# A change to a kernel

A Trainium2 kernel in Tile. Each change is traced through the code before it is run; then its result is given, and at the end why.

## The reference

~~~python
import jax, jax.numpy as jnp
from jax import lax
import numpy as np
D_MODEL = 2048
BATCH = 1
SEQ = 512
DEPTH = 1
D_MIX = D_MODEL
GM_WIDTH = D_MIX // 2
LRU_WIDTH = D_MIX - GM_WIDTH
CHUNK = 128
GM_HEADS = 8
GM_HEAD_DIM = GM_WIDTH // GM_HEADS
LRU_HEADS = 8
LRU_BLOCK = LRU_WIDTH // LRU_HEADS
LRU_CONV = 4
LRU_C = 8.0
FFN_MULT = 3
D_FF = FFN_MULT * D_MODEL
FFN_CONV = 3
IN_COLS = 2 * GM_WIDTH + 2 * LRU_WIDTH
RMS_EPS = 1e-6
LN_EPS = 1e-5
kernel_name = "hymba_style_gmlp_rglru_convffn"
def _rmsnorm(x, g):
    xf = x.astype(jnp.float32)
    y = xf * lax.rsqrt(jnp.mean(xf * xf, axis=-1, keepdims=True) + RMS_EPS)
    return (y * g.astype(jnp.float32)).astype(x.dtype)
def _layernorm(x, g, b):
    xf = x.astype(jnp.float32)
    mu = jnp.mean(xf, axis=-1, keepdims=True)
    xc = xf - mu
    y = xc * lax.rsqrt(jnp.mean(xc * xc, axis=-1, keepdims=True) + LN_EPS)
    return (y * g.astype(jnp.float32) + b.astype(jnp.float32)).astype(x.dtype)
def _causal_dwconv(x, w, b):
    k_width = w.shape[0]
    s = x.shape[1]
    xp = jnp.pad(x, ((0, 0), (k_width - 1, 0), (0, 0)))
    y = b
    for k in range(k_width):
        y = y + xp[:, k:k + s] * w[k]
    return y
def _spatial_gating(z, v_g, v_b, ws, bs):
    u, v = jnp.split(z, 2, axis=-1)
    v = _layernorm(v, v_g, v_b)
    bsz, s, _ = v.shape
    vc = v.reshape(bsz, s // CHUNK, CHUNK, GM_HEADS, GM_HEAD_DIM)
    mask = jnp.tril(jnp.ones((CHUNK, CHUNK), dtype=bool))
    w = jnp.where(mask[None], ws, jnp.zeros((), ws.dtype))
    mixed = jnp.einsum('hts,bcshd->bcthd', w, vc) + bs.T[None, None, :, :, None]
    return u * mixed.reshape(bsz, s, GM_WIDTH)
def _lru_combine(left, right):
    a1, b1 = left
    a2, b2 = right
    return a1 * a2, a2 * b1 + b2
def _rg_lru(x, wa, ba, wx, bx, lam):
    bsz, s, w = x.shape
    xh = x.reshape(bsz, s, LRU_HEADS, LRU_BLOCK)
    r = jax.nn.sigmoid(jnp.einsum('bshi,hij->bshj', xh, wa) + ba).reshape(bsz, s, w)
    i = jax.nn.sigmoid(jnp.einsum('bshi,hij->bshj', xh, wx) + bx).reshape(bsz, s, w)
    log_a = -LRU_C * r.astype(jnp.float32) * jax.nn.softplus(-lam.astype(jnp.float32))
    a = jnp.exp(log_a)
    mult = jnp.sqrt(-jnp.expm1(2.0 * log_a))
    b = mult * (i * x).astype(jnp.float32)
    _, h = lax.associative_scan(_lru_combine, (a, b), axis=1)
    return h.astype(x.dtype)
def setup_inputs(seed: int = 0) -> dict:
    key = jax.random.key(seed)
    ks = jax.random.split(key, 24)
    f32 = jnp.float32
    L = DEPTH
    def nrm(k, shape, scale):
        return jax.random.normal(k, shape, f32) * scale
    x = jax.random.normal(ks[0], (BATCH, SEQ, D_MODEL), f32)
    norm1_g = 1.0 + nrm(ks[1], (L, D_MODEL), 0.05)
    w_in = nrm(ks[2], (L, D_MODEL, IN_COLS), D_MODEL ** -0.5)
    gm_v_g = 1.0 + nrm(ks[3], (L, GM_WIDTH), 0.05)
    gm_v_b = nrm(ks[4], (L, GM_WIDTH), 0.02)
    gm_ws = nrm(ks[5], (L, GM_HEADS, CHUNK, CHUNK), CHUNK ** -0.5)
    gm_bs = 1.0 + nrm(ks[6], (L, GM_HEADS, CHUNK), 0.1)
    lru_conv_w = nrm(ks[7], (L, LRU_CONV, LRU_WIDTH), LRU_CONV ** -0.5)
    lru_conv_b = nrm(ks[8], (L, LRU_WIDTH), 0.02)
    lru_wa = nrm(ks[9], (L, LRU_HEADS, LRU_BLOCK, LRU_BLOCK), LRU_BLOCK ** -0.5)
    lru_ba = nrm(ks[10], (L, LRU_HEADS, LRU_BLOCK), 0.02)
    lru_wx = nrm(ks[11], (L, LRU_HEADS, LRU_BLOCK, LRU_BLOCK), LRU_BLOCK ** -0.5)
    lru_bx = nrm(ks[12], (L, LRU_HEADS, LRU_BLOCK), 0.02)
    a_c = jax.random.uniform(ks[13], (L, LRU_WIDTH), f32, 0.9, 0.999)
    a_base = a_c ** (1.0 / LRU_C)
    lru_lambda = jnp.log(a_base) - jnp.log1p(-a_base)
    gm_out_g = 1.0 + nrm(ks[14], (L, GM_WIDTH), 0.05)
    lru_out_g = 1.0 + nrm(ks[15], (L, LRU_WIDTH), 0.05)
    w_out = nrm(ks[16], (L, D_MIX, D_MODEL), D_MIX ** -0.5)
    norm2_g = 1.0 + nrm(ks[17], (L, D_MODEL), 0.05)
    ffn_w_up = nrm(ks[18], (L, D_MODEL, 2 * D_FF), D_MODEL ** -0.5)
    ffn_conv_w = nrm(ks[19], (L, FFN_CONV, 2 * D_FF), FFN_CONV ** -0.5)
    ffn_conv_b = nrm(ks[20], (L, 2 * D_FF), 0.02)
    ffn_w_down = nrm(ks[21], (L, D_FF, D_MODEL), D_FF ** -0.5)
    final_g = 1.0 + nrm(ks[22], (D_MODEL,), 0.05)
    return {
        "x": x, "norm1_g": norm1_g, "w_in": w_in,
        "gm_v_g": gm_v_g, "gm_v_b": gm_v_b, "gm_ws": gm_ws, "gm_bs": gm_bs,
        "lru_conv_w": lru_conv_w, "lru_conv_b": lru_conv_b,
        "lru_wa": lru_wa, "lru_ba": lru_ba, "lru_wx": lru_wx, "lru_bx": lru_bx,
        "lru_lambda": lru_lambda, "gm_out_g": gm_out_g, "lru_out_g": lru_out_g,
        "w_out": w_out, "norm2_g": norm2_g, "ffn_w_up": ffn_w_up,
        "ffn_conv_w": ffn_conv_w, "ffn_conv_b": ffn_conv_b, "ffn_w_down": ffn_w_down,
        "final_g": final_g,
    }
def reference(x, norm1_g, w_in, gm_v_g, gm_v_b, gm_ws, gm_bs, lru_conv_w, lru_conv_b,
              lru_wa, lru_ba, lru_wx, lru_bx, lru_lambda, gm_out_g, lru_out_g, w_out,
              norm2_g, ffn_w_up, ffn_conv_w, ffn_conv_b, ffn_w_down, final_g):
    for l in range(DEPTH):
        h = _rmsnorm(x, norm1_g[l])
        p = jnp.einsum('bsd,de->bse', h, w_in[l])
        z_gm = p[..., :2 * GM_WIDTH]
        g_lru = p[..., 2 * GM_WIDTH:2 * GM_WIDTH + LRU_WIDTH]
        x_lru = p[..., 2 * GM_WIDTH + LRU_WIDTH:]
        y_gm = _spatial_gating(jax.nn.gelu(z_gm), gm_v_g[l], gm_v_b[l], gm_ws[l], gm_bs[l])
        xr = _causal_dwconv(x_lru, lru_conv_w[l], lru_conv_b[l])
        y_lru = _rg_lru(xr, lru_wa[l], lru_ba[l], lru_wx[l], lru_bx[l], lru_lambda[l])
        y_lru = y_lru * jax.nn.gelu(g_lru)
        y = jnp.concatenate([_rmsnorm(y_gm, gm_out_g[l]), _rmsnorm(y_lru, lru_out_g[l])], axis=-1)
        x = x + jnp.einsum('bse,ed->bsd', y, w_out[l])
        h = _rmsnorm(x, norm2_g[l])
        up = jnp.einsum('bsd,df->bsf', h, ffn_w_up[l])
        up = _causal_dwconv(up, ffn_conv_w[l], ffn_conv_b[l])
        gate, val = jnp.split(up, 2, axis=-1)
        x = x + jnp.einsum('bsf,fd->bsd', jax.nn.gelu(gate) * val, ffn_w_down[l])
    return _rmsnorm(x, final_g)
_drawn_inputs = setup_inputs
def setup_inputs(seed=0):
    import zlib
    import numpy as np
    out = dict(_drawn_inputs(seed))
    spreads = {}
    factors = {'gm_v_g': 3.986, 'gm_v_b': 23.824, 'lru_ba': 24.114, 'lru_bx': 8.0, 'ffn_conv_b': 4.751}
    for name, (base, spread) in spreads.items():
        noise = np.random.default_rng([zlib.crc32(name.encode()), seed]).standard_normal(out[name].shape)
        drawn = base * np.exp(spread * noise) if base else spread * noise
        out[name] = __import__('jax').numpy.asarray(drawn.astype(out[name].dtype))
    for name, factor in factors.items():
        out[name] = (out[name] * factor).astype(out[name].dtype)
    return out
~~~

## The kernel

This version passes the check below.

~~~python
from contextlib import ExitStack
import concourse.bass as bass
import concourse.tile as tile
from concourse import mybir
from concourse._compat import with_exitstack
from concourse.masks import make_identity
F32 = mybir.dt.float32
F32R = mybir.dt.float32r
I32 = mybir.dt.int32
AF = mybir.ActivationFunctionType
ALU = mybir.AluOpType
P = 128
S = 512
D = 2048
KT = D // P
NS = S // P
NH = 8
RMS_EPS = 1e-6
LN_EPS = 1e-5
LOG2E = 1.4426950408889634
LN2_HI = 0.693359375
LN2_LO = -2.12194440e-4
V_N1 = 0
V_CW = V_N1 + 16
V_CB = V_CW + 32
V_BA = V_CB + 8
V_BX = V_BA + 8
V_LAM = V_BX + 8
V_GG = V_LAM + 8
V_LG = V_GG + 8
V_N2 = V_LG + 8
V_FW = V_N2 + 16
V_FB = V_FW + 288
V_END = V_FB + 96
B_U, B_V, B_G, B_X = 0, 2, 4, 6
NG = 12
NP = 24
CHUNKS = [range(0, 8), range(8, 16), range(16, 22)]
TAIL = 22
SLOTS = {1: (6, 5), 2: (4, 4), 3: (0, 6), 4: (5, 0), 5: (2, 2), 6: (1, 1), 7: (3, 3)}
ORDER = (1, 2, 6, 5, 3, 7, 4)
AHEAD = 600
EVAC = 150
def made_units():
    n_up = 24 * 8
    starts = [n_up + 4 * (c[0] - CHUNKS[0][0]) for c in CHUNKS]
    whole = list(range(8))
    for c, s in zip(CHUNKS, starts):
        whole += range(s - 8, s + len(c))
    end = starts[-1] + 4 * len(CHUNKS[-1])
    return whole, [u for u in range(n_up, end) if u not in whole]
@with_exitstack
def hybrid_block(ctx: ExitStack, tc: tile.TileContext, x, xT, w_in, w_out, w_up, w_dn, w_m4, w_m2, w_dl, wab, wsT, vec, bs, vgb, fg, out):
    nc = tc.nc
    const = ctx.enter_context(tc.tile_pool(name="const", bufs=1))
    def pool(name, side, bufs=1):
        return tc.alloc_tile_pool(name=name, bufs=bufs, side=side, reuse_waits="tile")
    def psum(name, bufs):
        return tc.alloc_tile_pool(name=name, bufs=bufs, space=bass.MemoryType.PSUM, reuse_waits="tile")
    rp = pool("rp", "right", 4)
    mx = pool("mx", "right")
    wp = pool("wp", "right")
    tp = pool("tp", "left")
    pp = psum("pp", 8)
    def bank():
        return pp.tile([P, S], F32, name="ps", tag="ps")
    def tmp(name, n=S):
        return tp.tile([P, S + 4], F32, name=name, tag="t", bufs=15)[:, 0:n]
    vc = const.tile([P, V_END], F32, name="vc")
    with tc.high_priority(offset=2000):
        nc.scalar.dma_start(vc[:, 0:V_CW], vec[:, 0:V_CW])
    zeros = tmp("zeros", P)
    nc.vector.memset(zeros, 0.0)
    warm = bank()
    for _ in range(8):
        nc.tensor.matmul(warm[:, 0:P], lhsT=zeros, rhs=zeros, start=True, stop=True)
    table = const.tile([P, 1], F32, name="table")
    nc.scalar.activation(table, zeros[:, 0:1], AF.Gelu_apprx_tanh)
    ident = const.tile([P, P], F32, name="ident")
    make_identity(nc, ident)
    tiny = const.tile([P, 1], F32, name="tiny")
    nc.gpsimd.memset(tiny, 1e-36)
    ones = const.tile([P, 1], F32, name="ones")
    nc.gpsimd.memset(ones, 1.0)
    def col(at):
        return vc[:, at:at + 1]
    def split(h, l, src):
        nc.scalar.copy(h, src)
        nc.vector.tensor_tensor(l, src, h.bitcast(F32), ALU.subtract)
    def split_scaled(h, l, src, g):
        nc.scalar.activation(h, src, AF.Identity, scale=g)
        nc.vector.scalar_tensor_tensor(l, src, g, h.bitcast(F32), ALU.mult, ALU.subtract)
    def wchunk(src, with_row=None):
        parts = []
        with tc.high_priority(offset=AHEAD):
            raw = wp.tile([P, 4, 512], F32, name="wraw", tag="wraw", bufs=2)
            srcv = src.rearrange("p (a b) -> p a b", a=4)
            if with_row is None:
                nc.sync.dma_start(raw, srcv)
            for i in range(2):
                h = wp.tile([P, 2, 512], F32R, name="wh", tag="wh", bufs=3)
                l = wp.tile([P, 2, 512], F32R, name="wl", tag="wl", bufs=3)
                if with_row is None:
                    split(h, l, raw[:, 2 * i:2 * i + 2])
                else:
                    for kk in range(2):
                        split_rows, squares, width = with_row(2 * i + kk)
                        cuts = range(0, 512, width)
                        for c in cuts:
                            nc.sync.dma_start(raw[:, 2 * i + kk, c:c + width], srcv[:, 2 * i + kk, c:c + width])
                        split_rows()
                        for c in cuts:
                            split(h[:, kk, c:c + width], l[:, kk, c:c + width], raw[:, 2 * i + kk, c:c + width])
                        squares()
                parts.append((h, l))
        return parts
    def mm3(ps, a, b, start, stop):
        ah, al = a
        bh, bl = b
        nc.tensor.matmul(ps, lhsT=ah, rhs=bh, start=start, stop=False)
        nc.tensor.matmul(ps, lhsT=ah, rhs=bl, start=False, stop=False)
        nc.tensor.matmul(ps, lhsT=al, rhs=bh, start=False, stop=stop)
    def sl(pair, *idx):
        return tuple(t[idx] for t in pair)
    def cols(pair, i):
        return tuple(t[:, i * P:(i + 1) * P] for t in pair)
    def project(w, block, act, channel_major, between=None, with_row=None):
        ps = [bank() for _ in range(4)]
        def load(kc):
            return wchunk(w[block, kc], with_row and (lambda kk: with_row(kc * 4 + kk)))
        ahead = load(0)
        for kc in range(4):
            parts = ahead
            for i, wt in enumerate(parts):
                for kk in range(2):
                    k = kc * 4 + i * 2 + kk
                    for j in range(4):
                        if channel_major:
                            a, b = sl(wt, slice(None), kk, slice(j * P, (j + 1) * P)), act[k]
                        else:
                            a, b = cols(act[k], j), sl(wt, slice(None), kk, slice(None))
                        mm3(ps[j], a, b, k == 0, k == KT - 1)
            if kc < 3:
                ahead = load(kc + 1)
            if between is not None:
                between(kc)
        return ps
    def add_square(acc, y, first):
        if first:
            nc.scalar.activation(acc, y, AF.Square)
        else:
            sq = tmp("sq")
            nc.scalar.activation(sq, y, AF.Square)
            nc.vector.tensor_tensor(acc, acc, sq, ALU.add)
    def rsqrt(dst, v):
        n = v.shape[-1]
        y = mx.tile([P, n], F32, name="rs_y", tag="rs_y", bufs=2)
        t = mx.tile([P, n], F32, name="rs_t", tag="rs_t", bufs=2)
        p = mx.tile([P, n], F32, name="rs_p", tag="rs_p", bufs=2)
        nc.vector.tensor_scalar(t.bitcast(I32), v.bitcast(I32), 1, None, ALU.logical_shift_right)
        nc.vector.tensor_scalar(y.bitcast(I32), t.bitcast(I32), -1.0, float(0x5F3759DF), ALU.mult, ALU.add)
        nc.vector.scalar_tensor_tensor(t, y, -0.5, y, ALU.mult, ALU.mult)
        nc.vector.tensor_tensor(t, t, v, ALU.mult)
        nc.vector.scalar_tensor_tensor(y, t, 1.5, y, ALU.add, ALU.mult)
        nc.vector.tensor_tensor(t, y, y, ALU.mult)
        nc.vector.tensor_tensor(t, t, v, ALU.mult)
        nc.vector.tensor_scalar(p, t, 0.375, -1.25, ALU.mult, ALU.add)
        nc.vector.tensor_tensor(t, t, p, ALU.mult)
        nc.vector.scalar_tensor_tensor(dst, t, 1.875, y, ALU.add, ALU.mult)
    def rms_rstd(dst, sums, width, n):
        m = sums.shape[-1]
        v = mx.tile([P, n], F32, name="rms_v", tag="rms_v", bufs=2)
        if m > 1:
            nc.vector.tensor_reduce(v, sums, mybir.AxisListType.X, ALU.add)
            sums = v
        else:
            sums = sums[:, :, 0]
        nc.vector.tensor_scalar(v, sums, 1.0 / width, RMS_EPS, ALU.mult, ALU.add)
        rsqrt(dst, v)
    def channel_rstd(dst, sq, width):
        ps = bank()
        for st in range(NS):
            nc.tensor.matmul(ps[:, st:st + 1], lhsT=sq[:, st * P:(st + 1) * P], rhs=ones, start=True, stop=True)
        rms_rstd(dst, ps[:, 0:NS].rearrange("p (a b) -> p a b", b=1), width, NS)
    def along_free(dst, r):
        ps = bank()
        for st in range(NS):
            b = mx.tile([P, P], F32, name="rb", tag="rb", bufs=2)
            nc.vector.tensor_copy(b, r[:, st:st + 1].to_broadcast([P, P]))
            nc.tensor.transpose(ps[:, st * P:(st + 1) * P], b, ident)
        nc.vector.tensor_copy(dst, ps)
    yl = pool("yl", "left")
    yraw = yl.tile([P, NH, S], F32, name="yraw")
    xp = pool("xp", "left")
    xg = []
    sqx = mx.tile([P, S], F32, name="sqs")
    rstd1 = const.tile([P, NS], F32, name="rstd1")
    rstd1b = mx.tile([P, S], F32, name="rstdb")
    def norm1(kc):
        if kc == 1:
            nc.sync.dma_start(vc[:, V_CW:V_END], vec[:, V_CW:V_END])
        elif kc == 2:
            channel_rstd(rstd1, sqx, D)
        elif kc == 3:
            along_free(rstd1b, rstd1)
    def load_rows(k):
        upto = k + 1 if k < 4 else min(KT, 4 + (k - 3) * 3 // 2)
        first = len(xg)
        rows = [tmp("xt") for _ in range(first, upto)]
        for n, xt in enumerate(rows):
            nc.sync.dma_start(xt, xT[:, first + n])
            xg.append(tuple(xp.tile([P, S], F32R, name=f"xg{c}", tag=f"xg{c}", bufs=KT) for c in "hl"))
        def split_rows():
            for n, xt in enumerate(rows):
                split_scaled(*xg[first + n], xt, col(V_N1 + first + n))
        def squares():
            for n, xt in enumerate(rows):
                add_square(sqx, xt, first + n == 0)
        return split_rows, squares, 512 if k else 256
    E = mybir.EngineType
    with tc.manual_schedule(engines={E.SP, E.Activation, E.DVE}):
        px0 = project(w_in, B_X, xg, True, norm1, load_rows)
    def small(name):
        return const.tile([P, NH], F32, name=name)
    lam = vc[:, V_LAM:V_LAM + 8]
    nl, nx, nr, ne, c2 = small("nl"), small("nx"), small("nr"), small("ne"), small("c2")
    nc.vector.tensor_scalar(nl, lam, -1.0, 0.0, ALU.mult, ALU.max)
    nc.vector.tensor_scalar(nx, lam, -1.0, None, ALU.mult)
    nc.vector.tensor_tensor(nx, nx, lam, ALU.min)
    nc.vector.tensor_scalar(nx, nx, -87.0, None, ALU.max)
    nc.vector.tensor_scalar(ne, nx, LOG2E, 12582912.0, ALU.mult, ALU.add)
    nc.vector.tensor_scalar(ne, ne, 12582912.0, None, ALU.subtract)
    nc.vector.scalar_tensor_tensor(nr, ne, -LN2_HI, nx, ALU.mult, ALU.add)
    nc.vector.scalar_tensor_tensor(nr, ne, -LN2_LO, nr, ALU.mult, ALU.add)
    nc.vector.tensor_scalar(c2, nr, 1.0 / 5040, None, ALU.mult)
    for f in (720, 120, 24, 6, 2, 1):
        nc.vector.scalar_tensor_tensor(c2, c2, 1.0 / f, nr, ALU.add, ALU.mult)
    nc.vector.tensor_scalar(nx.bitcast(I32), ne, 127.0, 8388608.0, ALU.add, ALU.mult)
    nc.vector.scalar_tensor_tensor(ne, c2, 1.0, nx, ALU.add, ALU.mult)
    nc.vector.tensor_scalar(nr, ne, 2.0, None, ALU.add)
    nc.vector.reciprocal(nr, nr)
    nc.vector.tensor_tensor(nr, ne, nr, ALU.mult)
    nc.vector.tensor_tensor(nx, nr, nr, ALU.mult)
    nc.vector.tensor_scalar(c2, nx, 1.0 / 15, None, ALU.mult)
    for f in (13, 11, 9, 7, 5, 3):
        nc.vector.scalar_tensor_tensor(c2, c2, 1.0 / f, nx, ALU.add, ALU.mult)
    nc.vector.scalar_tensor_tensor(c2, c2, 1.0, nr, ALU.add, ALU.mult)
    nc.vector.scalar_tensor_tensor(c2, c2, 2.0, nl, ALU.mult, ALU.add)
    nc.vector.tensor_scalar(c2, c2, 4.0, None, ALU.mult)
    def padded(ps, scale, pad):
        t = tmp("pad", S + 4)
        nc.gpsimd.memset(t[:, 0:pad], 0.0)
        with tc.high_priority(offset=EVAC):
            nc.vector.tensor_tensor(t[:, pad:pad + S], ps, scale, ALU.mult)
        return t
    def taps(dst, t, width, at, step, bias):
        nc.scalar.activation(dst, t[:, width - 1:width - 1 + S], AF.Identity, bias=bias, scale=col(at + (width - 1) * step))
        for i in range(width - 2, -1, -1):
            nc.vector.scalar_tensor_tensor(dst, t[:, i:i + S], col(at + i * step), dst, ALU.mult, ALU.add)
    def lru_in(ps, half):
        xr4 = rp.tile([P, 4, S], F32, name="xr4", tag="r")
        rows = [padded(ps[j], rstd1b, 3) for j in range(4)]
        for j in range(4):
            e = half * 4 + j
            taps(xr4[:, j], rows[j], 4, V_CW + e, 8, col(V_CB + e))
        return xr4
    ga = {}
    def load_gate(e):
        raw = tmp("graw", 2 * P).rearrange("p (a b) -> p a b", a=2)
        nc.gpsimd.dma_start(raw, wab[e])
        ga[e] = tuple(xp.tile([P, 2, P], F32R, name=f"ga{n}", tag=f"ga{n}", bufs=4) for n in "hl")
        split(*ga[e], raw)
    def gate_rows(xr4, j):
        pair = tuple(yl.tile([P, S], F32R, name=f"xr{n}", tag=f"xr{n}", bufs=2) for n in "hl")
        split(*pair, xr4[:, j])
        return pair
    def lru_gate(pair, xr4, t4, half, j):
        e = half * 4 + j
        gates = []
        for n in range(2):
            ps = bank()
            mm3(ps, sl(ga[e], slice(None), n, slice(None)), pair, True, True)
            t = tmp("gate")
            nc.scalar.activation(t, ps, AF.Sigmoid, bias=col((V_BA, V_BX)[n] + e))
            gates.append(t)
        nc.scalar.activation(t4[:, j], gates[0], AF.Tanh, scale=c2[:, e:e + 1])
        nc.vector.tensor_tensor(xr4[:, j], gates[1], xr4[:, j], ALU.mult)
    sqs = sqx
    def lru_roots(t4):
        roots = [tmp("root") for _ in range(4)]
        for j in range(4):
            nc.scalar.activation(roots[j], t4[:, j], AF.Sqrt, bias=tiny)
        return roots
    def lru_scan(ix4, t4, roots, half, j):
        t, s, b = t4[:, j], roots[j], ix4[:, j]
        p = tmp("p")
        nc.scalar.activation(p, t, AF.Identity, bias=1.0)
        q = tmp("q")
        nc.vector.reciprocal(q, s)
        nc.vector.tensor_tensor(q, q, t, ALU.mult)
        nc.vector.tensor_tensor(q, q, s, ALU.add)
        nc.vector.tensor_tensor(b, b, q, ALU.mult)
        nc.vector.reciprocal(s, p)
        nc.vector.tensor_tensor(b, b, s, ALU.mult)
        nc.vector.scalar_tensor_tensor(t, t, 1.0, s, ALU.subtract, ALU.mult, reverse0=True)
        nc.vector.tensor_tensor_scan(yraw[:, half * 4 + j], t, b, 0.0, ALU.mult, ALU.add)
    def lru_out(gl, half, j):
        y = yraw[:, half * 4 + j]
        nc.vector.tensor_tensor(y, y, gl[j], ALU.mult)
        add_square(sqs, y, half + j == 0)
    def gelu_gate(ps):
        gl = []
        for j in range(4):
            g = tmp("g")
            with tc.high_priority(offset=EVAC):
                nc.vector.tensor_tensor(g, ps[j], rstd1b, ALU.mult)
            nc.scalar.activation(g, g, AF.Gelu_apprx_tanh)
            gl.append(g)
        return gl
    def gates_of(xr4, half):
        t4 = rp.tile([P, 4, S], F32, name="t4", tag="r")
        pairs = [gate_rows(xr4, 0)]
        def step(kc):
            if kc < 3:
                pairs.append(gate_rows(xr4, kc + 1))
            lru_gate(pairs[kc], xr4, t4, half, kc)
        return t4, step
    load_gate(0)
    xr0 = lru_in(px0, 0)
    t0, step0 = gates_of(xr0, 0)
    def in_x1(kc):
        load_gate(1 + kc)
        step0(kc)
    px1 = project(w_in, B_X + 1, xg, True, in_x1)
    xr1 = lru_in(px1, 1)
    roots0 = lru_roots(t0)
    def in_g0(kc):
        if kc < 3:
            load_gate(5 + kc)
        if kc % 2 == 0:
            lru_scan(xr0, t0, roots0, 0, kc // 2)
    gl0 = gelu_gate(project(w_in, B_G, xg, True, in_g0))
    t1, step1 = gates_of(xr1, 1)
    def in_g1(kc):
        step1(kc)
        if kc < 2:
            lru_scan(xr0, t0, roots0, 0, 2 + kc)
        else:
            for j in (2 * kc - 4, 2 * kc - 3):
                lru_out(gl0, 0, j)
    gl1 = gelu_gate(project(w_in, B_G + 1, xg, True, in_g1))
    roots1 = lru_roots(t1)
    def in_v(i, kc):
        if kc % 2 == 0:
            lru_scan(xr1, t1, roots1, 1, 2 * i + kc // 2)
        else:
            lru_out(gl1, 1, 2 * i + kc // 2)
    def gelu_rows(b, between):
        ps = project(w_in, b, xg, False, between)
        t = rp.tile([P, NS, S], F32, name="uv", tag="r")
        for st in range(NS):
            nc.scalar.activation(t[:, st], ps[st], AF.Gelu_apprx_tanh, scale=rstd1[:, st:st + 1])
        return t
    vv = [gelu_rows(B_V + i, lambda kc: in_v(i, kc)) for i in range(2)]
    bn = const.tile([P, NS, 2, 6], F32, name="bn")
    mv = const.tile([P, NS, 2], F32, name="mv")
    rv = const.tile([P, NS], F32, name="rv")
    vvar = const.tile([P, NS], F32, name="vvar")
    for st in range(NS):
        for i in range(2):
            nc.vector.bn_stats(bn[:, st, i], vv[i][:, st])
        nc.vector.bn_aggr(mv[:, st], bn[:, st].rearrange("p a b -> p (a b)"))
    nc.vector.tensor_scalar(vvar, mv[:, :, 1], LN_EPS, None, ALU.add)
    rsqrt(rv, vvar)
    vgb_t = [[tmp("vgb") for _ in range(2)] for _ in range(2)]
    for a in range(2):
        for i in range(2):
            nc.gpsimd.dma_start(vgb_t[a][i], vgb[a:a + 1, i * 512:(i + 1) * 512].broadcast_to([P, 512]))
    for i in range(2):
        for st in range(NS):
            t = vv[i][:, st]
            nc.vector.tensor_scalar(t, t, mv[:, st, 0:1], rv[:, st:st + 1], ALU.subtract, ALU.mult)
            nc.vector.tensor_tensor(t, t, vgb_t[0][i], ALU.mult)
            nc.vector.tensor_tensor(t, t, vgb_t[1][i], ALU.add)
    uu = []
    for i in range(2):
        ps = project(w_in, B_U + i, xg, True)
        t = rp.tile([P, 4, S], F32, name="uu", tag="r")
        for j in range(4):
            nc.vector.tensor_tensor(t[:, j], ps[j], rstd1b, ALU.mult)
            nc.scalar.activation(t[:, j], t[:, j], AF.Gelu_apprx_tanh)
        uu.append(t)
    xp.release()
    yg = pool("yg", "right")
    ygm = [tuple(yg.tile([P, S], F32R, name=f"ygm{n}", tag=f"ygm{n}", bufs=NH) for n in "hl") for _ in range(NH)]
    vp = pool("vp", "right")
    sqg = vp.tile([P, S], F32, name="sqg")
    ylru = []
    for e in range(NH):
        if e < 2:
            pair = tuple(yl.tile([P, S], F32R, name=f"xr{n}", tag=f"xr{n}", bufs=2) for n in "hl")
        else:
            pair = tuple(vp.tile([P, S], F32R, name=f"ylru{n}", tag=f"ylru{n}", bufs=NH - 2) for n in "hl")
        split_scaled(*pair, yraw[:, e], col(V_LG + e))
        ylru.append(pair)
    ws = vp.tile([P, NH, P], F32, name="ws")
    nc.gpsimd.dma_start(ws, wsT.rearrange("p (h t) -> p h t", h=NH))
    nc.gpsimd.affine_select(ws, ws, pattern=[[0, NH], [1, P]], compare_op=ALU.is_ge, fill=0.0, base=0, channel_multiplier=-1)
    bsb = vp.tile([P, NH, P], F32, name="bsb")
    nc.gpsimd.dma_start(bsb.rearrange("p h t -> p (h t)"), bs.broadcast_to([P, NH * P]))
    x2 = [None] * 4
    rstd_l = const.tile([P, NS], F32, name="rstd_l")
    rstd_g = const.tile([P, NS], F32, name="rstd_g")
    def out_proj(d, half, ysrc, rstd, x_in, between=None):
        ps = [bank() for _ in range(NS)]
        for c in range(2):
            parts = wchunk(w_out[d, half * 2 + c])
            for i, wt in enumerate(parts):
                for kk in range(2):
                    e = c * 4 + i * 2 + kk
                    for st in range(NS):
                        mm3(ps[st], cols(ysrc[e], st), sl(wt, slice(None), kk, slice(None)), e == 0, e == NH - 1)
            if between is not None:
                between(c)
        for st in range(NS):
            nc.vector.scalar_tensor_tensor(x_in[:, st], ps[st], rstd[:, st:st + 1], x_in[:, st], ALU.mult, ALU.add)
    def load_x(d):
        t = rp.tile([P, NS, 512], F32, name="x2", tag="r")
        nc.gpsimd.dma_start(t, x.rearrange("(st p) d -> p st d", p=P)[:, :, d * 512:(d + 1) * 512])
        return t
    def spatial(i):
        for j in range(4):
            h = i * 4 + j
            ps = bank()
            for c in range(NS):
                nc.tensor.matmul(ps[:, c * P:(c + 1) * P], lhsT=vv[i][:, c, j * P:(j + 1) * P], rhs=ws[:, h], start=True, stop=True)
            y = uu[i][:, j]
            m = tmp("mix")
            nc.vector.tensor_tensor(m.rearrange("p (c t) -> p c t", c=NS), ps.rearrange("p (c t) -> p c t", c=NS), bsb[:, h:h + 1].broadcast_to([P, NS, P]), ALU.add)
            nc.vector.tensor_tensor(y, y, m, ALU.mult)
            split_scaled(*ygm[h], y, col(V_GG + h))
            add_square(sqg, y, h == 0)
    def lru_norm(c):
        if c == 0:
            channel_rstd(rstd_l, sqs, 1024)
        spatial(c)
    x2[0] = load_x(0)
    out_proj(0, 1, ylru, rstd_l, x2[0], lru_norm)
    for d in range(1, 4):
        x2[d] = load_x(d)
        out_proj(d, 1, ylru, rstd_l, x2[d], lambda c: channel_rstd(rstd_g, sqg, 1024) if (d, c) == (3, 0) else None)
    vp.release()
    yl.release()
    ss2 = const.tile([P, NS, 4], F32, name="ss2")
    x2d = [tc.dram_tile([P, NS, 512], F32, name=f"x2d{d}") for d in range(4)]
    ad = [tc.dram_tile([P, 4, 256], F32, name=f"ad{i}") for i in range(NP)]
    def squares2(d):
        nc.gpsimd.dma_start(x2d[d], x2[d])
        for st in range(NS):
            sq = pools["t"].tile([P, S], F32, name="sq", tag="sq", bufs=2)
            nc.scalar.activation(sq, x2[d][:, st], AF.Square, accum_out=ss2[:, st, d:d + 1])
    tp.release()
    wq = pool("wq", "left", 3)
    pools = {"t": pool("ts", "right")}
    def slots(name, n=8):
        return wq.tile([P, n, 256], F32, name=name, tag=name)
    class Weights:
        def __init__(self, src, made=None):
            self.src, self.made = src, made
        def load(self):
            self.q = q = slots("q")
            if self.made is None:
                nc.sync.dma_start(q[:, 4:8], self.src)
            else:
                nc.sync.dma_start(q[:, 4 - self.made.shape[1]:4], self.made)
                nc.sync.dma_start(q[:, 4:7], self.src[:, 0:3])
        def sums(self):
            q = self.q
            if self.made is None:
                nc.vector.tensor_tensor(q[:, 2:4], q[:, 5:7], q[:, 7:8].broadcast_to([P, 2, 256]), ALU.add)
            elif self.made.shape[1] == 4:
                return
            nc.vector.tensor_tensor(q[:, 1], q[:, 2], q[:, 6], ALU.add)
            nc.vector.tensor_tensor(q[:, 0], q[:, 1], q[:, 4], ALU.add)
        def pair(self):
            self.hl = tuple(wq.tile([P, 7, 256], F32R, name=f"w{n}", tag=f"w{n}") for n in "hl")
            split(*self.hl, self.q[:, 0:7])
    act = {}
    class Acts:
        def __init__(self, m, src=None, fill=None):
            self.m, self.src, self.fill = m, src, fill
        def load(self):
            self.q = slots("q")
            if self.fill is None:
                nc.sync.dma_start(self.q[:, 4:8], self.src)
            else:
                self.fill(self.q)
        def sums(self):
            q = self.q
            nc.vector.tensor_tensor(q[:, 2:4], q[:, 7:8].broadcast_to([P, 2, 256]), q[:, 5:7], ALU.subtract)
            nc.vector.tensor_tensor(q[:, 1], q[:, 6], q[:, 2], ALU.subtract)
            nc.vector.tensor_tensor(q[:, 0], q[:, 4], q[:, 1], ALU.subtract)
        def pair(self):
            self.hl = act_tiles(self.m, [P, 7, 256])
            split(*self.hl, self.q[:, 0:7])
            act[self.m] = self.hl
            if self.fill is not None and self.m in (2, 4):
                scale_rows(1 + self.m // 2)
    class Plain:
        def __init__(self, srcs, out):
            self.srcs, self.out = srcs, out
        def load(self):
            self.q = slots("q")
            n = 8 // len(self.srcs)
            for i, src in enumerate(self.srcs):
                nc.sync.dma_start(self.q[:, i * n:(i + 1) * n], src)
        def sums(self):
            pass
        def pair(self):
            self.hl = [self.out(i) for i in range(2)]
            for i, hl in enumerate(self.hl):
                split(*hl, self.q[:, 4 * i:4 * i + 4].rearrange("p a b -> p (a b)"))
    stream = []
    halves = []
    place, a_place = {}, {}
    done = [0, 0, 0]
    def rest_of_loads():
        while halves:
            halves.pop(0)()
    def prepare(upto, last=None):
        last = len(stream) - 1 if last is None else last
        for n in range(done[2], upto + 1):
            for i, step, ahead in ((0, "load", 1), (1, "sums", 1), (2, "pair", 0), (0, "load", 2)):
                for k in range(done[i], min(n + ahead, last) + 1):
                    if step == "sums":
                        rest_of_loads()
                    getattr(stream[k], step)()
                    done[i] = k + 1
    ups = [(g, v) for g in range(NG) for v in range(2)]
    units = [(w_up[g + NG * v, m], m) for g, v in ups for m in range(8)]
    starts = []
    made = {}
    for c in CHUNKS:
        starts.append(len(units))
        units += [(w_dn[n, p], p - c[0]) for n in range(4) for p in c]
    n_up = starts[0]
    whole, halved = made_units()
    rows = {}
    for k, u in enumerate(whole):
        t = tc.dram_tile([P, 4, 256], F32, name=f"made{u}")
        made[u], rows[u] = t, [
            (t.rearrange("(a b) c d -> a (b c d)", b=2), w_m4[k, 0:512].rearrange("(a b) c -> a (b c)", b=8)),
            (t.rearrange("(a b) c d -> a (b c d)", b=2), w_m4[k, 512:1024].rearrange("(a b) c -> a (b c)", b=8)),
            (t[:, 0:2], w_m4[k, 1024:1280].rearrange("(p a) c -> p a c", p=P)),
            (t[:, 0], w_m4[k, 1280:1408]),
        ]
    for k, u in enumerate(halved):
        t = tc.dram_tile([P, 2, 256], F32, name=f"made{u}")
        view = t.rearrange("(a b) c d -> a (b c d)", b=4)
        made[u], rows[u] = t, [(view, w_m2[k, i * 256:i * 256 + 256].rearrange("(a b) c -> a (b c)", b=8)) for i in range(2)]
    to_make = []
    order = sorted(rows)
    for i in range(8, len(order), 4):
        group = order[i:i + 4]
        to_make += [(r, *rows[u][r]) for r in range(4) for u in group if r < len(rows[u])]
    start_make = [(r, *rows[u][r]) for r in range(4) for u in order[:8]]
    def make(todo, n):
        for _ in range(min(n, len(todo))):
            r, dst, src = todo.pop(0)
            how = {"accum_op": ALU.add} if r else {}
            nc.gpsimd.dma_start(dst, src, max_dma_last_dim=8192, **how)
    make(start_make, len(start_make))
    def act_tiles(m, shape):
        a = pools["a2" if m == 7 else "a1"]
        return tuple(a.tile(shape, F32R, name=f"a{n}{m}", tag=f"a{n}{m}") for n in "hl")
    def scale_rows(d):
        for st in range(NS):
            t = x2[d][:, st]
            if d < 2:
                nc.vector.tensor_scalar(t, t, rstd2[:, st:st + 1], None, ALU.mult)
            else:
                nc.scalar.mul(t, t, rstd2[:, st:st + 1])
    def from_rows(m):
        def turn(q, kk):
            k = 2 * m + kk
            ps = pools["tr"].tile([P, S], F32, name="tr", tag="tr")
            for st in range(NS):
                nc.tensor.transpose(ps[:, st * P:(st + 1) * P], x2[k // 4][:, st, (k % 4) * P:(k % 4 + 1) * P], ident)
            at = 4 if kk else 6
            nc.scalar.activation(q[:, at:at + 2].rearrange("p a b -> p (a b)"), ps, AF.Identity, scale=col(V_N2 + k))
            if kk and m == 7:
                mx.release()
                rp.release()
                pools["a2"] = pool("a2", "left")
                pools["t"] = pool("tu", "right")
        def fill(q):
            turn(q, 0)
            halves.append(lambda: turn(q, 1))
        return fill
    spread = (0, 1, 3, 4, 6, 7, 9, 10)
    after = {}
    for m in range(8):
        after.setdefault(max(2, m), []).append(Acts(m, fill=from_rows(m)))
    for c, s in zip(CHUNKS, starts):
        for i, p in enumerate(c):
            after.setdefault(s - 8 + spread[i] + 3, []).append(Acts(i, src=ad[p]))
    def half_tiles(d):
        if d < 3:
            return lambda i: act_tiles(2 * d + i, [P, 1024])
        return lambda i: tuple(wq.tile([P, 1024], F32R, name=f"w{n}", tag=f"w{n}") for n in "hl")
    last_a = Plain([ad[TAIL], ad[TAIL + 1]], lambda i: act_tiles(6 + i, [P, 1024]))
    DORD = (2, 0, 1, 3)
    last_w = [Plain([w_dl[d].rearrange("p (a b) -> p a b", a=8)], half_tiles(i)) for i, d in enumerate(DORD)]
    for u, (src, _) in enumerate(units):
        place[u] = len(stream)
        stream.append(Weights(src, made.get(u)))
        for a in after.get(u, ()):
            if a.fill is not None:
                a_place[a.m] = len(stream)
            stream.append(a)
        if u == len(units) - 5:
            stream.append(last_a)
        if u == len(units) - 2:
            stream.append(last_w[0])
    stream += last_w[1:]
    def ready(u):
        if u < 7:
            return a_place[u + 1 if u else 0]
        n = len(units)
        return place[u + 3] - 1 if u + 3 < n else place[n - 1] + max(0, u - n + 2)
    for d in range(4):
        if d == 3:
            prepare(place[2], place[2])
        out_proj(d, 0, ygm, rstd_g, x2[d], lambda c: squares2(d - 1) if d and c == 0 else None)
    squares2(3)
    rstd2 = const.tile([P, NS], F32, name="rstd2")
    rms_rstd(rstd2, ss2, D, NS)
    scale_rows(0)
    pools["t"].release()
    yg.release()
    wp.release()
    pp.release()
    pools["a1"] = pool("a1", "left")
    pools["tr"] = psum("tr", 1)
    pools["ps"] = psum("q0", 7)
    ctx.enter_context(tc.manual_schedule())
    idle = pools["tr"].tile([P, S], F32, name="tr", tag="tr")
    for _ in range(40):
        nc.tensor.matmul(idle[:, 0:256], lhsT=stream[0].hl[0][:, 0, 0:P], rhs=stream[0].hl[0][:, 1], start=True, stop=True)
    first = a_place[0]
    stream[first].load()
    rest_of_loads()
    stream[first].sums()
    scale_rows(1)
    stream[first].pair()
    stream[first + 1].load()
    rest_of_loads()
    stream[first + 1].sums()
    stream[first + 1].pair()
    stream[first + 2].load()
    done[:] = [first + 3, first + 2, first + 2]
    def qbank():
        return pools["ps"].tile([P, S], F32, name="qs", tag="qs")
    def product(q, p, a, w, up, first, last):
        sa, sb = SLOTS[p]
        if first:
            q[p] = qbank().rearrange("p (t n) -> p t n", t=2)
        for t in range(2):
            s, r = ((w, sb), (a, sa)) if up else ((a, sa), (w, sb))
            sh, slo = (h[:, s[1], t * P:(t + 1) * P] for h in s[0])
            rh, rlo = (h[:, r[1]] for h in r[0])
            for n, (x_, y_) in enumerate(((sh, rh), (sh, rlo), (slo, rh))):
                nc.tensor.matmul(q[p][:, t], lhsT=x_, rhs=y_, start=first and t == 0 and n == 0, stop=last and t == 1 and n == 2, skip_group_check=True)
    lazy = {}
    def later(step, f):
        lazy.setdefault(step, []).append(f)
    def t_tile(name, shape, bufs=1):
        return pools["t"].tile(shape, F32, name=name, tag=name, bufs=bufs)
    def flat(q):
        return q.rearrange("p t n -> p (t n)")
    def combine(q, c1, c11, c12, c21, c22):
        tt = nc.vector.tensor_tensor
        nc.scalar.copy(c1, q[1])
        tt(c11, c1, q[2], ALU.add)
        v, w = t_tile("v", [P, 2, 256]), t_tile("w", [P, 2, 256])
        tt(v, q[6], c1, ALU.subtract)
        tt(w, q[5], v, ALU.add)
        tt(c12, w, q[3], ALU.add)
        tt(c22, w, q[7], ALU.add)
        tt(v, v, q[7], ALU.add)
        tt(c21, q[4], v, ALU.subtract)
    gates = {}
    def up_block(g, val, u0):
        q = {}
        for m in range(8):
            prepare(ready(u0 + m))
            for p in ORDER:
                product(q, p, act[m], stream[place[u0 + m]].hl, True, m == 0, m == 7)
                if p == 6:
                    rest_of_loads()
            make(to_make, 2)
            if m == 7 and u0 == 0:
                pads[:] = [t_tile(f"pad{n}", [P, 2, S + 2]) for n in range(2)]
                for t in pads:
                    nc.gpsimd.memset(t[:, :, 0:2], 0.0)
            for f in lazy.pop(u0 + m, ()):
                f()
        c1 = t_tile("c1", [P, 2, 256])
        lo, hi = slice(2, 258), slice(258, 514)
        combine(q, c1, pads[0][:, :, lo], pads[1][:, :, lo], pads[0][:, :, hi], pads[1][:, :, hi])
        if u0 == 0:
            pools["ps"].release()
            pools["tr"].release()
            pools["ps"] = psum("q1", 8)
        def tap(n, j, f):
            if val:
                dst = t_tile("cv", [P, 2, S])if j == 0 else cvs[n]
                cvs[n] = dst
            else:
                if j == 0:
                    gates[n] = t_tile("gate", [P, 2, S], 2)
                dst = gates[n]
            nc.scalar.activation(dst[:, j], pads[n][:, j, 2:2 + S], AF.Identity, bias=col(V_FB + f), scale=col(V_FW + 2 * 96 + f))
        def rest(n, j, f):
            dst = (cvs if val else gates)[n][:, j]
            for i in (1, 0):
                nc.vector.scalar_tensor_tensor(dst, pads[n][:, j, i:i + S], col(V_FW + i * 96 + f), dst, ALU.mult, ALU.add)
            if val:
                gate = gates[n][:, j]
                nc.vector.tensor_tensor(gate, gate, dst, ALU.mult)
                at = 0 if j else 2
                nc.gpsimd.dma_start(ad[2 * g + n][:, at:at + 2], gate.rearrange("p (a b) -> p a b", a=2))
        def gelu(n, j):
            t = gates[n][:, j]
            nc.scalar.activation(t, t, AF.Gelu_apprx_tanh)
        cvs = {}
        at = u0 + 8
        for i, (n, j) in enumerate(((1, 0), (1, 1), (0, 0), (0, 1))):
            f = 48 * val + 4 * g + 2 * n + j
            step = at + (0, 1, 3, 4)[i]
            later(step, lambda n=n, j=j, f=f: tap(n, j, f))
            later(step + 1, lambda n=n, j=j, f=f: rest(n, j, f))
            if not val:
                later(step + 2, lambda n=n, j=j: gelu(n, j))
    pads = []
    for b, (g, val) in enumerate(ups):
        up_block(g, val, 8 * b)
    ss3 = const.tile([P, NS, 5], F32, name="ss3")
    xs = {}
    def down_block(ci, n, u0):
        tt = nc.vector.tensor_tensor
        size = len(CHUNKS[ci])
        q = {}
        for m in range(size):
            prepare(ready(u0 + m))
            if m == (6 if u0 == n_up else 1):
                if u0 == n_up:
                    pools["t"].release()
                    pools["x"] = pool("tx", "right")
                xs[n] = pools["x"].tile([P, NS, 512], F32, name="xs", tag="xs", bufs=2)
                nc.gpsimd.dma_start(xs[n], x2d[n])
            for p in ORDER:
                product(q, p, act[m], stream[place[u0 + m]].hl, False, m == 0, m == size - 1)
            for f in lazy.pop(u0 + m, ()):
                f()
        X = xs[n]
        X11, X12, X21, X22 = X[:, 0:2, 0:256], X[:, 0:2, 256:512], X[:, 2:4, 0:256], X[:, 2:4, 256:512]
        c1, c6, c5, c7 = (pools["x"].tile([P, 2, 256], F32, name="cc", tag="cc", bufs=4) for _ in range(4))
        nc.scalar.copy(c1, q[1])
        tt(X11, X11, q[2], ALU.add)
        nc.scalar.copy(c6, q[6])
        nc.scalar.copy(c5, q[5])
        tt(X12, X12, q[3], ALU.add)
        nc.scalar.copy(c7, q[7])
        tt(X21, X21, q[4], ALU.add)
        steps = [
            lambda: tt(X11, X11, c1, ALU.add),
            lambda: tt(c6, c6, c1, ALU.subtract),
            lambda: tt(c5, c5, c6, ALU.add),
            lambda: tt(X12, X12, c5, ALU.add),
            lambda: tt(c6, c6, c7, ALU.add),
            lambda: tt(X21, X21, c6, ALU.subtract),
            lambda: tt(c5, c5, c7, ALU.add),
            lambda: tt(X22, X22, c5, ALU.add),
        ]
        if u0 + size == len(units):
            prepare(len(stream) - 2)
            for f in steps:
                f()
            prepare(len(stream) - 1)
            return
        at = u0 + size
        for i in range(4):
            later(at + i, steps[2 * i])
            later(at + i, steps[2 * i + 1])
        if ci < 2 or n < 2:
            later(at + 3, lambda: nc.gpsimd.dma_start(x2d[n], X))
    for ci, s in enumerate(starts):
        for n in range(4):
            down_block(ci, n, s + n * len(CHUNKS[ci]))
    for n in range(2):
        xs[n] = slots("q").rearrange("p a b -> p (a b)").rearrange("p (a b) -> p a b", a=NS)
        nc.sync.dma_start(xs[n], x2d[n])
    fgt = [wq.tile([P, n * 512], F32, name=f"fg{t}", tag=f"w{t}") for t, n in (("h", 3), ("l", 1))]
    fgb = {}
    for i, d in enumerate(DORD):
        fgb[d] = fgt[0][:, i * 512:(i + 1) * 512] if i < 3 else fgt[1]
        nc.gpsimd.dma_start(fgb[d], fg[:, d * 512:(d + 1) * 512].broadcast_to([P, 512]))
    part = const.tile([P, NS], F32, name="part")
    for st in range(NS):
        last_rows = st == NS - 1
        pieces = [(i, d, 0, 512) for i, d in enumerate(DORD)]
        if last_rows:
            pieces[3:] = [(3, 3, 0, 256), (3, 3, 256, 512)]
        for n, (i, d, lo, hi) in enumerate(pieces):
            ps = qbank()[:, 0:hi - lo]
            for f in range(4):
                at = (0 if f % 2 else 1024 // 2) + st * P
                a = sl(last_a.hl[f // 2], slice(None), slice(at, at + P))
                w = sl(last_w[i].hl[f // 2], slice(None), slice(f % 2 * 512 + lo, f % 2 * 512 + hi))
                mm3(ps, a, w, f == 0, f == 3)
            t = xs[d][:, st, lo:hi]
            nc.vector.tensor_tensor(t, t, ps, ALU.add)
            sq = pools["x"].tile([P, 512], F32, name="sq", tag="cc", bufs=4)
            nc.scalar.activation(sq[:, 0:hi - lo], t, AF.Square, accum_out=ss3[:, st, n:n + 1])
            if last_rows and n < 3:
                nc.gpsimd.tensor_tensor(t, t, fgb[d][:, lo:hi], ALU.mult)
            if n == len(pieces) - 2:
                nc.vector.tensor_reduce(part[:, st:st + 1], ss3[:, st:st + 1, 0:n + 1], mybir.AxisListType.X, ALU.add)
                nc.vector.tensor_scalar(part[:, st:st + 1], part[:, st:st + 1], 1.0 / D, RMS_EPS, ALU.mult, ALU.add)
        v, y, u, r = (const.tile([P, 1], F32, name=f"r3{c}", tag=f"r3{c}", bufs=2) for c in "vyur")
        nc.scalar.activation(y, ss3[:, st, n:n + 1], AF.Sqrt, bias=part[:, st:st + 1], scale=1.0 / D)
        nc.vector.tensor_scalar(v, ss3[:, st, n:n + 1], 1.0 / D, part[:, st:st + 1], ALU.mult, ALU.add)
        nc.vector.reciprocal(y, y)
        nc.vector.scalar_tensor_tensor(u, y, -0.5, y, ALU.mult, ALU.mult)
        nc.vector.tensor_tensor(u, u, v, ALU.mult)
        nc.vector.scalar_tensor_tensor(r, u, 1.5, y, ALU.add, ALU.mult)
        order = [3, 0, 4, 1, 2] if last_rows else range(4)
        for n in order:
            _, d, lo, hi = pieces[n]
            t = xs[d][:, st, lo:hi]
            if not last_rows or n >= 3:
                nc.vector.scalar_tensor_tensor(t, t, r, fgb[d][:, lo:hi], ALU.mult, ALU.mult)
            elif n % 2:
                nc.vector.tensor_scalar(t, t, r, None, ALU.mult)
            else:
                nc.scalar.mul(t, t, r)
            eng = nc.scalar if last_rows and n % 2 == 0 else nc.sync
            eng.dma_start(out[st * P:(st + 1) * P, d * 512 + lo:d * 512 + hi], t)
    for p in (pools["x"], pools["ps"], pools["a2"], pools["a1"], wq):
        p.release()
def kernel(**inputs):
    import numpy as np
    import concourse.bacc as bacc
    from concourse.bass_utils import run_bass_kernel_spmd
    def c(a):
        return np.ascontiguousarray(a)
    i = {k: np.asarray(v) for k, v in inputs.items()}
    x = i["x"][0]
    def rows(a):
        return a.reshape(-1, P).T
    def quarters(w):
        b = w.reshape(-1, 2, P, w.shape[1] // 512, 2, 256).transpose(3, 0, 2, 4, 1, 5)
        return c(np.stack([b[:, :, :, 0, 1], b[:, :, :, 0, 0], b[:, :, :, 1, 1], b[:, :, :, 1, 0]], axis=3))
    w_up, w_dn = quarters(i["ffn_w_up"][0]), quarters(i["ffn_w_down"][0][:TAIL * 2 * P])
    units = [w_up[g + NG * v, m] for g in range(NG) for v in range(2) for m in range(8)]
    units += [w_dn[n, p] for ch in CHUNKS for n in range(4) for p in ch]
    whole, halved = made_units()
    def made(us, lists):
        return c(np.stack([np.concatenate([units[u][:, list(q)].reshape(-1, 256) for q in lists]) for u in us]))
    vec = np.concatenate(
        [rows(i["norm1_g"][0])]
        + [rows(i["lru_conv_w"][0, k]) for k in range(4)]
        + [rows(i["lru_conv_b"][0]), rows(i["lru_ba"][0].reshape(-1)), rows(i["lru_bx"][0].reshape(-1)), rows(i["lru_lambda"][0])]
        + [rows(i["gm_out_g"][0]), rows(i["lru_out_g"][0]), rows(i["norm2_g"][0])]
        + [rows(i["ffn_conv_w"][0, k]) for k in range(3)]
        + [rows(i["ffn_conv_b"][0])],
        axis=1,
    )
    arrays = {
        "x": c(x),
        "xT": c(x.T.reshape(KT, P, S).transpose(1, 0, 2)),
        "w_in": c(i["w_in"][0].reshape(4, 4, P, 8, 512).transpose(3, 0, 2, 1, 4)).reshape(8, 4, P, 2048),
        "w_out": c(i["w_out"][0].reshape(4, 4, P, 4, 512).transpose(3, 0, 2, 1, 4)).reshape(4, 4, P, 2048),
        "w_up": w_up,
        "w_dn": w_dn,
        "w_m4": made(whole, [(0, 2, 1, 2), (3, 3, 3, 3), (1, 1), (2,)]),
        "w_m2": made(halved, [(1, 2), (3, 3)]),
        "w_dl": c(i["ffn_w_down"][0][TAIL * 2 * P:].reshape(4, P, 4, 512).transpose(2, 1, 0, 3)).reshape(4, P, 2048),
        "wab": c(np.stack([i["lru_wa"][0], i["lru_wx"][0]], axis=2)),
        "wsT": c(i["gm_ws"][0].transpose(2, 0, 1)).reshape(P, 1024),
        "vec": c(vec),
        "bs": c(i["gm_bs"][0]).reshape(1, 1024),
        "vgb": c(np.stack([i["gm_v_g"][0], i["gm_v_b"][0]])),
        "fg": c(i["final_g"]).reshape(1, D),
    }
    nc = bacc.Bacc("TRN2", target_bir_lowering=False, num_devices=1)
    args = [nc.dram_tensor(n, a.shape, mybir.dt.from_np(a.dtype), kind="ExternalInput").ap() for n, a in arrays.items()]
    args.append(nc.dram_tensor("out", (S, D), F32, kind="ExternalOutput").ap())
    with tile.TileContext(nc) as tc:
        hybrid_block(tc, *args)
    r = run_bass_kernel_spmd(nc, [arrays], core_ids=[0])
    return r.results[0]["out"].reshape(1, S, D)
~~~

## The check

Each version is built for the chip and then run in the instruction-level simulator with its race detector on. The run must end, and the outputs must be finite and agree with the reference within bounds. A version can fail by a data race, a semaphore race, a deadlock, NaN or inf, wrong values, a read of memory that it has not written, or a refusal by the build. The simulator fills memory that was never written with NaN and refuses most reads of bytes that still belong to an earlier tile. Tile gives a tile its slot at its first write; tiles of one tag take their slots in the order in which the code first writes them, while other ready work may be reordered; a deadlock over slots is found when the kernel is built.

## Change 1, to the kernel above

~~~diff
--- before.py
+++ after.py
@@ -46,9 +46,8 @@
     starts = [n_up + 4 * (c[0] - CHUNKS[0][0]) for c in CHUNKS]
     whole = list(range(8))
     for c, s in zip(CHUNKS, starts):
-        whole += range(s - 8, s + len(c))
-    end = starts[-1] + 4 * len(CHUNKS[-1])
-    return whole, [u for u in range(n_up, end) if u not in whole]
+        whole += range(max(s - 8, n_up), s + len(c))
+    return whole, list(range(n_up - 8, n_up))
 @with_exitstack
 def hybrid_block(ctx: ExitStack, tc: tile.TileContext, x, xT, w_in, w_out, w_up, w_dn, w_m4, w_m2, w_dl, wab, wsT, vec, bs, vgb, fg, out):
     nc = tc.nc
@@ -548,28 +547,32 @@
     rows = {}
     for k, u in enumerate(whole):
         t = tc.dram_tile([P, 4, 256], F32, name=f"made{u}")
-        made[u], rows[u] = t, [
-            (t.rearrange("(a b) c d -> a (b c d)", b=2), w_m4[k, 0:512].rearrange("(a b) c -> a (b c)", b=8)),
-            (t.rearrange("(a b) c d -> a (b c d)", b=2), w_m4[k, 512:1024].rearrange("(a b) c -> a (b c)", b=8)),
-            (t[:, 0:2], w_m4[k, 1024:1280].rearrange("(p a) c -> p a c", p=P)),
-            (t[:, 0], w_m4[k, 1280:1408]),
+        flat = t.rearrange("(a b) c d -> a (b c d)", b=2)
+        first, second = (w_m4[k, i:i + 512].rearrange("(a b) c -> a (b c)", b=8) for i in (0, 512))
+        made[u], rows[u] = t, [[(flat[h], src[h]) for h in (slice(0, 32), slice(32, 64))] for src in (first, second)] + [
+            [(t[:, 0:2], w_m4[k, 1024:1280].rearrange("(p a) c -> p a c", p=P))],
+            [(t[:, 0], w_m4[k, 1280:1408])],
         ]
     for k, u in enumerate(halved):
         t = tc.dram_tile([P, 2, 256], F32, name=f"made{u}")
         view = t.rearrange("(a b) c d -> a (b c d)", b=4)
-        made[u], rows[u] = t, [(view, w_m2[k, i * 256:i * 256 + 256].rearrange("(a b) c -> a (b c)", b=8)) for i in range(2)]
-    to_make = []
-    order = sorted(rows)
-    for i in range(8, len(order), 4):
-        group = order[i:i + 4]
-        to_make += [(r, *rows[u][r]) for r in range(4) for u in group if r < len(rows[u])]
-    start_make = [(r, *rows[u][r]) for r in range(4) for u in order[:8]]
+        made[u], rows[u] = t, [[(view, w_m2[k, i * 256:i * 256 + 256].rearrange("(a b) c -> a (b c)", b=8))] for i in range(2)]
+    def in_turn(us):
+        todo = []
+        for a, b in zip(us + [None], [None] + us):
+            for u, r in ((a, 0), (b, 2), (a, 1), (b, 3)):
+                if u is not None and r < len(rows[u]):
+                    todo += [(r, dst, src) for dst, src in rows[u][r]]
+        return todo
     def make(todo, n):
         for _ in range(min(n, len(todo))):
             r, dst, src = todo.pop(0)
             how = {"accum_op": ALU.add} if r else {}
             nc.gpsimd.dma_start(dst, src, max_dma_last_dim=8192, **how)
-    make(start_make, len(start_make))
+    order = sorted(rows)
+    to_make = in_turn(order[8:])
+    n_make = len(to_make)
+    start_make = in_turn(order[:8])
     def act_tiles(m, shape):
         a = pools["a2" if m == 7 else "a1"]
         return tuple(a.tile(shape, F32R, name=f"a{n}{m}", tag=f"a{n}{m}") for n in "hl")
@@ -698,7 +701,7 @@
                 product(q, p, act[m], stream[place[u0 + m]].hl, True, m == 0, m == 7)
                 if p == 6:
                     rest_of_loads()
-            make(to_make, 2)
+            make(to_make, len(to_make) - n_make + n_make * (u0 + m + 1) // (n_up - 8))
             if m == 7 and u0 == 0:
                 pads[:] = [t_tile(f"pad{n}", [P, 2, S + 2]) for n in range(2)]
                 for t in pads:
~~~

### Trace

1. The hunks, in order.
 - `made_units`: the whole list loses the eight units before the first down chunk. The halved list becomes `range(n_up - 8, n_up)` instead of the remaining down units. This sets which `made{u}` DRAM tiles exist and the shapes of `w_m4` and `w_m2`.
 - Tile building: each round becomes a list of pieces. Rounds 0 and 1 of a whole unit are cut into two 32-row halves of the flat view. `flat`, `first` and `second` are new local names.
 - Ordering: `in_turn` replaces the groups of four. `to_make`, `n_make` and `start_make` are computed after `make`, and the line `make(start_make, len(start_make))` is removed.
 - `up_block`: the pace changes from two pieces a step to a running share of `n_make`.

2. Which units have made tiles? `n_up` = 24 * 8 = 192. `starts` = 192, 192 + 32 = 224, and 192 + 64 = 256.
 - Whole is 0..7, then `range(max(184, 192), 200)` = 192..199, then 216..231, then 248..261. That is 8 + 8 + 16 + 14 = 46 units.
 - Halved is 184..191.
 - The host calls the same `made_units`, so `w_m4` has 46 rows of 1408 and `w_m2` has 8 rows of 512. The kernel indexes `w_m4[k]` and `w_m2[k]` by the same enumeration.
 - The lists are disjoint, so no entry of `made` or `rows` is overwritten.

3. Do units that change category still get the right slots?
 - Down units such as 200 now have `made.get(u)` equal to None. `Weights.load` then fills `q[:, 4:8]` from `src`, and `sums` forms slots 2 and 3 from 5:7 plus 7, then slots 1 and 0. All of 0:7 is written before `pair`.
 - Units 184..191 have `made.shape[1]` = 2, so the load fills `q[:, 2:4]` and `q[:, 4:7]`. The lists `[(1, 2), (3, 3)]` give raw 1 + raw 3 and raw 2 + raw 3. That equals the sum formed on chip.

4. Are the halves of rounds 0 and 1 sound? `t.rearrange("(a b) c d -> a (b c d)", b=2)` is [64, 2048]. `w_m4[k, i:i + 512]` with `b=8` is also [64, 2048], which is 8192 bytes a row. The slices 0:32 and 32:64 cover all 64 rows on both sides. Every piece of round 0 carries r = 0, so it is a plain write; both round 1 pieces carry `accum_op`. Each piece names its destination once, and one piece's halves are disjoint.

5. Does `in_turn` keep the rounds of a unit in order? For `us` = [0, ..., 7], the first trip has a = 0, b = None: unit 0 rounds 0 and 1. The second has a = 1, b = 0: unit 1 round 0, unit 0 round 2, unit 1 round 1, unit 0 round 3. The last trip has a = None, b = 7: rounds 2 and 3 of unit 7. Each unit sees 0, 1, 2, 3. The Trainium skill's DMA page says two DMAs are not ordered by a shared queue, and that an accumulate must wait for an earlier access's semaphore; Tile tracks those DRAM tile accesses and makes that wait. For halved units `r < len(rows[u])` drops rounds 2 and 3.

6. Does the pace finish in time?
 - A whole unit has 2 + 2 + 1 + 1 = 6 pieces and a halved unit 2. `order[8:]` holds 8 halved and 38 whole units, so `n_make` = 16 + 228 = 244.
 - At step u the argument is the target `244 * (u + 1) // 184` less the pieces already issued, which is `n_make - len(to_make)`. At u = 0 it is 1, at u = 91 the total is 122, and at u = 183 it is 244.
 - Afterwards `len(to_make)` is 0, so `min(n, 0)` issues nothing.
 - The sixteen pieces of 184..191 come first, and are issued by about u = 12. They are read near u = 180. Unit 192 follows directly, and unit 261 is issued by u = 183. Writers precede readers in the code.

7. Do the new names collide? `flat` is a DRAM view inside the loop and is rebound by `def flat(q)` later, before any call. `first` is rebound by `first = a_place[0]` before `stream[first].load()`. The functions that use `first` as a parameter or local keep their own. Nothing breaks.

8. Who issues the pieces of units 0..7?
 - `order[:8]` is 0..7, because `sorted(rows)` starts with the whole units 0..7. `to_make` starts at `order[8:]` = 184, so it holds none of them.
 - They are in `start_make = in_turn(order[:8])`, 48 pieces.
 - The new text following it is `def act_tiles(m, shape):`. The only call that consumed `start_make` was `make(start_make, len(start_make))`, and it stands as a removed line with no replacement.

9. Could the call have moved somewhere unchanged? The hunk headers answer this. The first hunk shifts lines by -1, the second starts at 548 / 547 and grows from 28 to 32 lines, giving +3. The third starts at 698 / 701, also +3. No line was added between them, and the third hunk's only call names `to_make`. The unchanged code calls `make` nowhere else. So `start_make` is a list that nobody reads.

10. Are the tiles still read? `made[u]` is set for u = 0..7 in the `whole` loop, so `Weights(src, made.get(u))` takes the made branch. During the mixer's output projection at d = 3, `prepare(place[2], place[2])` runs `load` on the streams up to unit 2. That executes `nc.sync.dma_start(q[:, 4 - self.made.shape[1]:4], self.made)`, with `made.shape[1]` = 4. It reads all of `made0` into `q[:, 0:4]`. No DMA writes `made0`, since its rows are only in `start_make`.

11. What follows from the read? The DRAM tile has no write, so there is no producer for Tile to order the load behind. The bytes hold the simulator's fill for unwritten memory, which is NaN. `sums` returns at once for four made slots, so nothing overwrites 0:4. `pair` then splits `q[:, 0:7]`, and those slots go into the matmuls, first in the warm-up on `idle` and then in `up_block(0, 0, 0)`. If the read itself were allowed, NaN would reach `gate` and every output column. The first event is the read of memory nobody wrote; whether build or simulator reports it is not in the printed lines.

12. Weighing. The made-unit lists, piece shapes, round order and pacing all close. The missing issue of `start_make` is certain on every schedule, and is met at the first stream load. The forecast is failure by a read of never-written `made0`, with NaN in the output as the second-best description should the read itself be let through.

Verdict before the run: it reads memory that it has not written, or goes out of bounds (chance of passing: 2 in 100).

### Result

The version produced NaN or inf.

~~~text
NonfiniteError: made0_3491 has 131072 nan elements, 100%
~~~

## Trying a fix

Steps 8 and 10 of the trace found this fault. The message's `made0_3491` is the tile of unit 0, and its 131072 elements are 128 * 4 * 256, so all of it is unwritten. The repair has to issue `start_make` once, after both lists exist and before the first load.

~~~diff
--- before.py
+++ after.py
@@ -574,4 +574,5 @@
     n_make = len(to_make)
     start_make = in_turn(order[:8])
+    make(start_make, len(start_make))
     def act_tiles(m, shape):
         a = pools["a2" if m == 7 else "a1"]
~~~

The call issues all 48 pieces of units 0 to 7 before any stream load, with `make` already defined and each unit's rounds in order 0, 1, 2, 3. `to_make` and `n_make` are separate and stay as they are. The new risk is a fault that the NaN hid: the two-row-half pieces, the halved units 184 to 191, or the deadline of the paced pieces. The counts recomputed in the trace support all three, so passing is likely. Chance of passing: 92 in 100.

The patched version passed the check.

The run confirms the cure: with the 48 pieces of units 0 to 7 issued once, the whole change passes, though the patched version was not run on a chip. The patch keeps the new unit lists, pieces and pace. The forecast's "two-row-half pieces" are two halves of 32 rows each, `slice(0, 32)` and `slice(32, 64)`. No run tested a hunk alone.

## Why change 1 failed

The rule comes from the statement of the simulator under "The check": memory that was never written is NaN. Tile can order a load behind a write only where the code issues that write, and building the list of a write's arguments issues nothing. Before the change, `make(start_make, len(start_make))` stood ahead of the loads and protected them.

The fault is there on a chip too: the code loads whatever HBM held as slots 0 to 3 of each of units 0 to 7, and those enter the matmuls.

The trace in hindsight. The forecast of failure and its cause were right, but step 12 and the verdict put a reported read of unwritten memory first and NaN second, and the run reported NaN. Steps 8 and 9 decided the cause, step 10 found the read, and step 11 predicted the NaN fill; these steps hold. The trace left open whether the read would be refused. The message names NaN in the `made0` tile itself, not in an output, and does not say at which instruction it was found. The counts hold when redone: 46 whole and 8 halved units, 6 pieces for a whole unit, 16 + 228 = 244, and 48 pieces left unissued. The trace named no second fault, and the pass of the patched version showed none.

To carry over. When a change rebuilds work lists and replaces the block around them, check that each list built is still consumed by a call, and that every tile still read has a write that some line issues.
